# A change to a kernel

A Trainium2 kernel in Tile. Each change is traced through the code before it is run; then its result is given, and at the end why.

## The inputs

From the reference program:

~~~python
D_MODEL = 1024
BATCH = 1
SEQ = 256
DEPTH = 2
CTX_LEN = 256
GRID_W = 64
EPS = 1e-6
NEG = -1e30
LB_FLOOR = 1e-30
ML_HEADS = 4
ML_HD = 96
ML_W = ML_HEADS * ML_HD
ML_CHUNK = 64
M_INIT = -1e30
HG_HEADS = 4
HG_DV = 64
HG_DK = 128
HG_W = HG_HEADS * HG_DV
HG_FW = HG_HEADS * HG_DK
HG_CHUNK = 32
DA_HEADS = 4
DA_HD = 48
DA_VD = 2 * DA_HD
DA_W = DA_HEADS * DA_VD
Q_BLOCK = 128
ROPE_BASE = 10000.0
D_MIX = ML_W + HG_W + DA_W
D_FF = ((8 * D_MODEL + 3 * 256 - 1) // (3 * 256)) * 256
IN_SIZES = (ML_W, ML_W, ML_W, ML_W, 2 * ML_HEADS, 2 * ML_HEADS,
            HG_FW, 2 * HG_FW, HG_W, HG_W,
            2 * DA_HEADS * DA_HD, 2 * DA_HEADS * DA_HD, DA_W)
D_IN = sum(IN_SIZES)
kernel_name = 'hybrid_mlstm_hgrn2_diffattn_dit_block'
_drawn_inputs = setup_inputs
def setup_inputs(seed: int = 0) -> dict:
    key = jax.random.key(seed)
    ks = jax.random.split(key, 24)
    f32 = jnp.float32
    L = DEPTH
    D = D_MODEL
    def nrm(k, shape, s):
        return s * jax.random.normal(k, shape, f32)
    return {
        'x': nrm(ks[0], (BATCH, SEQ, D), 1.0),
        'c': nrm(ks[1], (BATCH, D), 1.0),
        'ctx': nrm(ks[2], (BATCH, CTX_LEN, D), 1.0),
        'c_ctx': nrm(ks[3], (D,), 1.0),
        'w_ada': nrm(ks[4], (L, D, 6 * D), 0.5 * D ** -0.5),
        'b_ada': nrm(ks[5], (L, 6 * D), 0.02),
        'g_pre_mix': 1.0 + nrm(ks[6], (L, D), 0.1),
        'g_post_mix': 1.0 + nrm(ks[7], (L, D), 0.1),
        'g_pre_ffn': 1.0 + nrm(ks[8], (L, D), 0.1),
        'g_post_ffn': 1.0 + nrm(ks[9], (L, D), 0.1),
        'w_in': nrm(ks[10], (L, D, D_IN), D ** -0.5),
        'b_in': nrm(ks[11], (L, D_IN), 0.02),
        'w_out': nrm(ks[12], (L, D_MIX, D), D_MIX ** -0.5),
        'ml_f_bias': jnp.linspace(3.0, 6.0, 2 * ML_HEADS, dtype=f32)[None] + nrm(ks[13], (L, 2 * ML_HEADS), 0.1),
        'ml_norm': 1.0 + nrm(ks[14], (L, ML_W), 0.1),
        'hg_lb': nrm(ks[15], (L, 2 * HG_FW), 1.0),
        'hg_norm': 1.0 + nrm(ks[16], (L, HG_W), 0.1),
        'da_lambda': nrm(ks[17], (L, 4, DA_HD), 0.1),
        'da_norm': 1.0 + nrm(ks[18], (L, DA_VD), 0.1),
        'w_ffn_gate': nrm(ks[19], (L, D, D_FF), D ** -0.5),
        'w_ffn_up': nrm(ks[20], (L, D, D_FF), D ** -0.5),
        'w_ffn_down': nrm(ks[21], (L, D_FF, D), D_FF ** -0.5),
    }
def setup_inputs(seed=0):
    import zlib
    import numpy as np
    out = dict(_drawn_inputs(seed))
    spreads = {}
    factors = {}
    for name, (base, spread) in spreads.items():
        noise = np.random.default_rng([zlib.crc32(name.encode()), seed]).standard_normal(out[name].shape)
        drawn = base * np.exp(spread * noise) if base else spread * noise
        out[name] = jnp.asarray(drawn.astype(out[name].dtype))
    for name, factor in factors.items():
        out[name] = (out[name] * factor).astype(out[name].dtype)
    return out
~~~

## The kernel

This version passes the check below. Parts that the changes do not touch are left out, as marked.

~~~python
import math
from contextlib import ExitStack
import numpy as np
import concourse.bass as bass
import concourse.tile as tile
from concourse import mybir
from concourse.masks import make_identity
from concourse._compat import with_exitstack
F32 = mybir.dt.float32
F32R = mybir.dt.float32r
U8 = mybir.dt.uint8
BF16 = mybir.dt.bfloat16
AF = mybir.ActivationFunctionType
ALU = mybir.AluOpType
AX = mybir.AxisListType
P = 128
D = 1024
KD = D // P
DEPTH = 2
EPS = 1e-6
NEG = -1e30
FLOOR = 1e-30
DFF = 2816
ML_H, ML_D = 4, 96
HG_H, HG_V = 4, 64
DA_H, DA_D, DA_V = 4, 48, 96
GRID_W = 64
O_MLQ, O_MLV, O_MLO, O_MLI = 0, 768, 1152, 1536
O_HGQ, O_HGF, O_HGV = 1552, 2064, 3088
O_DAQ, O_DAV = 3600, 4368
C_U, C_L, C_J, C_COS, C_SIN, C_N = 0, 128, 256, 384, 432, 480
LEVELS = (1, 2, 4, 8, 16, 32, 64)
SMALL = 5
def const_table():
# ... lines 35 to 40 left out
    row = np.repeat(np.arange(n // GRID_W), GRID_W).astype(np.float32)
    col = np.tile(np.arange(GRID_W), n // GRID_W).astype(np.float32)
# ... lines 43 to 49 left out
def mask_table():
    s, t = np.arange(P)[:, None], np.arange(P)[None, :]
    m = [((s % 32) // (2 * lv) == t // (2 * lv)) & ((s % 32) // lv != t // lv) for lv in LEVELS[:SMALL]]
    return np.concatenate([x[:, :32] for x in m], axis=1).astype(np.float32)
def vap(base, off, dims):
    return bass.AP(tensor=base.tensor, offset=base.offset + off,
                   ap=[list(base.ap[0])] + [list(d) for d in dims])
WSP = 2
PK = 7
NPT = 2
NMM = 4
HP1, AHEAD, CHAIN = 20, 2000, 4000
WARM = (7, 0, 10, 0, 2, 4, 6, 3)
NAH = 2
KPOOL = (0, 1, 0, 0, 0, 0, 0)
def lockstep(*gens):
    gens = list(gens)
    while gens:
        for g in list(gens):
            try:
                next(g)
            except StopIteration:
                gens.remove(g)
@with_exitstack
def dit_block(ctx: ExitStack, tc: tile.TileContext, x, c, ctx_in, c_ctx, w_ada, b_ada, g_pre_mix,
# ... lines 75 to 77 left out
    V, S, G, PE, SY = nc.vector, nc.scalar, nc.gpsimd, nc.tensor, nc.sync
    pool = lambda name, bufs=1, **kw: ctx.enter_context(tc.tile_pool(name=name, bufs=bufs, **kw))
# ... lines 80 to 82 left out
    hp = pool("hp")
    yp = pool("yp")
    wp = pool("wp")
    sm = pool("sm", 2)
# ... lines 87 to 93 left out
    def nm(s):
        uid[0] += 1
        return f"{s}_{uid[0]}"
    def pst(shape, mm=False):
        if mm:
            return psm.tile(shape, F32, tag="mm", name=nm("mm"))
        return psx.tile(shape, F32, tag="mx", name=nm("mx"))
    r128 = lambda a: a.rearrange("(k p) -> k p", p=P)
    early = ExitStack()
    ep = early.enter_context(tc.tile_pool(name="early", bufs=1, reuse_waits="tile"))
    rowA = ep.tile([40, P], F32, tag="rows", name="rowA")
    aw0 = ep.tile([P, KD, 2, P], F32, tag="aw", name=nm("aw"), bufs=4)
    def load_aw(aw, k, i):
        SY.dma_start(out=aw[:, :, i, :], in_=w_ada[0, :, i * D + k * P:i * D + (k + 1) * P].rearrange("(k p) n -> p k n", p=P))
# ... lines 108 to 112 left out
    R = [None] * 4
    def load_rows():
        for t in range(4):
            R[t] = res.tile([P, D], F32, tag=f"R{t}", name=nm("R"))
            SY.dma_start(out=R[t], in_=(ctx_in if t < 2 else x)[0, (t % 2) * P:(t % 2 + 1) * P, :])
    load_rows()
    ident = const.tile([P, P], F32, tag="ident", name="ident")
    make_identity(nc, ident)
    acc0 = [pst([P, 512], mm=i < NMM) for i in range(4)]
    def warm(n):
        for _ in range(n):
            PE.matmul(acc0[3][:, :P], lhsT=ident, rhs=ident, start=True, stop=True, skip_group_check=True)
    warm(WARM[0])
    with tc.high_priority(offset=AHEAD):
# ... lines 127 to 129 left out
        cc = const.tile([P, 40], F32, tag="cc", name="cc")
        V.tensor_copy(cc, prow[:, 0:40])
        sig = const.tile([P, 16], F32, tag="sig", name="sig")
        S.activation(sig, cc[:, 0:16], AF.Sigmoid)
        csil = const.tile([P, KD, 32], F32, tag="csil", name="csil")
# ... lines 135 to 137 left out
    esel = const.tile([P, 2, 32], F32, tag="esel", name="esel")
# ... lines 139 to 141 left out
    mhalf = const.tile([P, 16], F32, tag="mhalf", name="mhalf")
    V.memset(mhalf, -0.5)
    adaC, ggd = {}, {}
    ADA_COLS = ((0, D), (2 * D,), (3 * D, 4 * D), (5 * D,))
    def ada_group(l, g, place):
# ... lines 147 to 149 left out
        ba = par.tile([P, 512], F32, tag="ba", name=nm("ba"))
# ... lines 151 to 155 left out
        def load(i, k):
            raw = wp.tile([P, D], F32, tag="araw", name=nm("araw"), bufs=2)
            SY.dma_start(out=raw, in_=w_ada[l, k * P:(k + 1) * P, c01[i]:c01[i] + D])
            return raw
# ... lines 160 to 174 left out
        ps = psa.tile([P, 512], F32, tag="ada", name=nm("ada"))
# ... lines 176 to 180 left out
        if g % 2:
            gp = par.tile([64, 512], F32, tag="gp", name=nm("gp"))
# ... lines 183 to 186 left out
            gd = drp.tile([2, D], F32, tag=f"gd{l}{g}", name=nm("gd"))
# ... lines 188 to 190 left out
        else:
# ... lines 192 to 194 left out
            cm = par.tile([P, 4, 4, 2], F32, tag=f"adaC{g}", name=nm("adaC"))
# ... lines 196 to 200 left out
    def ada_step():
        pace[0] += 1
        if pending and pace[0] % pace[1] == 0:
            try:
                next(pending[0])
            except StopIteration:
                pending.pop(0)
                ada_step_now()
    def ada_step_now():
        if pending:
            try:
                next(pending[0])
            except StopIteration:
                pending.pop(0)
                ada_step_now()
    def ada_flush():
        while pending:
            ada_step_now()
    def wload(srcs, hold=None, eng=None):
        tot = sum(src.shape[1] for src in srcs)
        dims = [P, 4, 256] if tot <= 256 else [P, 2, 512]
        raw = wp.tile(dims, F32, tag="wraw", name=nm("wraw"), bufs=3)
        if hold is not None:
            hi, lo = hold
        else:
            hi = wp.tile(dims, F32R, tag="whi", name=nm("whi"), bufs=2)
            lo = wp.tile(dims, F32R, tag="wlo", name=nm("wlo"), bufs=2)
        n = 0
        for src in srcs:
            nk, w = src.shape[0] // P, src.shape[1]
            SY.dma_start(out=raw[:, :nk, n:n + w], in_=src.rearrange("(k p) n -> p k n", p=P))
            n += w
        with tc.high_priority(offset=AHEAD):
            S.copy(hi[:, :nk, :n], raw[:, :nk, :n])
            (eng or V).tensor_tensor(lo[:, :nk, :n], raw[:, :nk, :n], hi[:, :nk, :n], op=ALU.subtract)
        return hi, lo
    def mm(ps, lhs, rhs, first, last):
        PE.matmul(ps, lhsT=lhs, rhs=rhs, start=first, stop=last, skip_group_check=True)
    def upper(ps, blk, act, t, first):
        hi, _, ks = blk
        for kk, k in enumerate(ks):
            mm(ps, act(0, k, t), hi[:, kk], first and kk == 0, False)
            mm(ps, act(1, k, t), hi[:, kk], False, False)
    def lower(ps, blk, act, t, last):
        _, lo, ks = blk
        for kk, k in enumerate(ks):
            mm(ps, act(0, k, t), lo[:, kk], False, last and k == ks[-1])
    def blocks_of(srcs, holds=None):
        k0 = 0
        for si, pieces in enumerate(srcs):
            nk, n = pieces[0].shape[0] // P, sum(p.shape[-1] for p in pieces)
            hi, lo = wload(pieces, holds and holds[si])
            yield hi[:, :, :n], lo[:, :, :n], range(k0, k0 + nk)
            k0 += nk
    def gemm_tm(srcs, act, tiles, evac, pre=None):
        n = sum(p.shape[-1] for p in srcs[0])
        tiles = list(tiles)
        wide = n > 256
        bank = lambda t: t if wide else t // 2
        banks = {b: pst([P, 512] if wide else [P, 2, 256], mm=True) for b in sorted({bank(t) for t in tiles})}
        dst = lambda t: banks[t][:, :n] if wide else banks[bank(t)][:, t % 2, :n]
        new = lambda t: wide or t - 1 not in tiles or t % 2 == 0
        for si, blk in enumerate(blocks_of(srcs)):
            end = si == len(srcs) - 1
            if pre is not None and end:
                pre()
            if wide and end:
                for t in tiles:
                    upper(dst(t), blk, act, t, si == 0)
                    lower(dst(t), blk, act, t, True)
                    evac([t], dst(t))
            else:
                for t in tiles:
                    upper(dst(t), blk, act, t, si == 0 and new(t))
                for t in tiles:
                    lower(dst(t), blk, act, t, end)
            ada_step()
        if not wide:
            for tb, b in banks.items():
                tt = [t for t in tiles if bank(t) == tb]
                evac(tt, b[:, tt[0] % 2:tt[-1] % 2 + 1, :n])
    def gemm_bt(cols, act, tiles, evac):
        blks = [list(blocks_of(srcs, holds)) for srcs, holds in cols]
        for t in tiles:
            for ci, bl in enumerate(blks):
                ps = pst([P, 512], mm=True)
                for blk in bl:
                    upper(ps, blk, act, t, blk is bl[0])
                for blk in bl:
                    lower(ps, blk, act, t, blk is bl[-1])
                evac(ci, t, ps)
    def gemm_cm(srcs, t0, t1, evac):
        n = srcs[0][0].shape[-1]
        banks = [pst([P, 512], mm=True) for _ in range(n // P)]
        k0 = 0
        for si, pieces in enumerate(srcs):
            nk = pieces[0].shape[0] // P
            hi, lo = wload(pieces)
            end = si == len(srcs) - 1
            for cb, b in enumerate(banks):
                for kk in range(nk):
                    w = hi[:, kk, cb * P:(cb + 1) * P]
                    mm(b[:, :t1 - t0], w, hT[0][:, k0 + kk, t0:t1], si == 0 and kk == 0, False)
                    mm(b[:, :t1 - t0], w, hT[1][:, k0 + kk, t0:t1], False, False)
            for cb, b in enumerate(banks):
                for kk in range(nk):
                    mm(b[:, :t1 - t0], lo[:, kk, cb * P:(cb + 1) * P], hT[0][:, k0 + kk, t0:t1], False, end and kk == nk - 1)
            k0 += nk
            ada_step()
        for cb, b in enumerate(banks):
            evac(cb, b[:, :t1 - t0])
    def w_src(w, c0, n):
        return [[w[kh * 512:(kh + 1) * 512, c0:c0 + n]] for kh in range(2)]
    def mod_cols(l, which):
        cm = adaC[l, 2 * which]
        gk = "gpm" if which == 0 else "gpf"
        gsrc = cols[:, pos[gk, l]:pos[gk, l] + 8]
        u = par.tile([P, 2, KD], F32, tag=f"u{which}", name=nm("u"))
        for r in range(2):
            V.scalar_tensor_tensor(
                out=u[:, r, :].rearrange("p (j c) -> p j c", j=2),
                in0=cm[:, :, 2:4, r].rearrange("p c j -> p j c"), scalar=1.0,
                in1=gsrc.rearrange("p (j c) -> p j c", j=2),
                op0=ALU.add, op1=ALU.mult)
        return (lambda r, k: u[:, r, k:k + 1]), (lambda r, k: cm[:, k % 4, k // 4, r:r + 1])
    def rstd(ss, n, width):
        o = sm.tile([P, 4], F32, tag="rstd", name=nm("rstd"), bufs=8)
        G.tensor_scalar(o[:, :width], ss, 1.0 / n, EPS, ALU.mult, ALU.add)
        G.tensor_tensor(o[:, :width], o[:, :width], mhalf[:, :width], op=ALU.pow)
        return o[:, :width]
    hT = [hp.tile([P, KD, 512], F32R, tag=f"hT{i}", name=f"hT{i}") for i in range(2)]
    hact = lambda i, k, t: hT[i][:, k, t * P:(t + 1) * P]
    def norm_rows(t, xn):
        ss = sm.tile([P, 1], F32, tag="ss", name=nm("ss"), bufs=4)
        S.activation(xn, R[t], AF.Square, accum_out=ss)
        rs = rstd(ss, D, 1)
        V.tensor_scalar_mul(xn, R[t], rs)
        return xn
    def norm_scr(p_, tag, bufs=1):
        a = p_.tile([P, 4, 768], F32, tag=tag, name=nm("nsc"), bufs=bufs)
        return vap(a, 0, [[D, 2], [1, D]]), vap(a, 2 * D, [[512, 2], [256, 2], [1, 256]])
    def norm_T(u, s, hf, scr, xs=None, ahead=True):
        r = 1 if hf == 0 else 0
        xn, hs = scr
# ... lines 345 to 348 left out
        for i in range(2):
            for kp in range(nah):
                for kk in range(2):
                    PE.transpose(pts[kp][:, kk, i, :], xs[i][:, (2 * kp + kk) * P:(2 * kp + kk + 1) * P], ident)
        for kp in range(KD // 2):
            if kp < nah:
                pt = pts[kp]
            else:
                pt = pst([P, 2, 2, P])
                for kk in range(2):
                    for i in range(2):
                        PE.transpose(pt[:, kk, i, :], xs[i][:, (2 * kp + kk) * P:(2 * kp + kk + 1) * P], ident)
            h = hs[:, kp % 2]
            for kk in range(2):
                k = 2 * kp + kk
                src = pt[:, kk].rearrange("p a b -> p (a b)")
                if kk == 0:
                    S.activation(h[:, kk], src, AF.Identity, bias=s(r, k), scale=u(r, k))
                else:
                    V.tensor_scalar(h[:, kk], src, u(r, k), s(r, k), ALU.mult, ALU.add)
            sl = slice(hf * 256, hf * 256 + 256)
            S.copy(hT[0][:, 2 * kp:2 * kp + 2, sl], h)
            V.tensor_sub(hT[1][:, 2 * kp:2 * kp + 2, sl], h, hT[0][:, 2 * kp:2 * kp + 2, sl])
    def post_norm(t, Z, zss, out=None):
        s1 = sm.tile([P, 1], F32, tag="ss", name=nm("ss"), bufs=4)
        V.tensor_scalar(zss, zss, 1.0 / D, EPS, ALU.mult, ALU.add, accum_out=s1)
        rs = sm.tile([P, 1], F32, tag="rstd", name=nm("rstd"), bufs=8)
        G.tensor_tensor(rs, s1, mhalf[:, :1], op=ALU.pow)
        for c_ in (slice(0, D),) if out is None else (slice(0, D // 2), slice(D // 2, D)):
            V.scalar_tensor_tensor(out=R[t][:, c_], in0=Z[:, c_], scalar=rs, in1=R[t][:, c_], op0=ALU.mult, op1=ALU.add)
            if out is not None:
                SY.dma_start(out=out[0, (t - 2) * P:(t - 1) * P, c_], in_=R[t][:, c_])
    def gate_rows(l, which, r, p_):
        t = p_.tile([P, D], F32, tag=f"gg{r}", name=nm("gg"))
        G.dma_start(out=t, in_=ggd[l, which][r].partition_broadcast(P))
        return t
# ... lines 385 to 387 left out
    b1 = const.tile([P, KD], F32, tag="b1", name="b1")
    V.tensor_scalar_add(b1, cc[:, 32:40], 1.0)
    ars, w0s = {}, {}
    def first_mod(k):
        aw = aw0
        if k > 0:
            aw = ep.tile([P, KD, 2, P], F32, tag="aw", name=nm("aw"), bufs=4)
# ... lines 395 to 398 left out
        ps = psa.tile([P, 256], F32, tag="ada", name=nm("ada"))
        for i in range(2):
            for j in range(4):
                PE.matmul(ps[32 * j:32 * j + 32, :], lhsT=csil[:, 2 * j + i, :],
                          rhs=aw[:, 2 * j + i].rearrange("p a b -> p (a b)"), start=i == 0, stop=i == 1, skip_group_check=True)
        ars[k] = ep.tile([P, 2, P], F32, tag="ar", name=nm("ar"), bufs=2)
        with tc.high_priority(offset=AHEAD):
            V.tensor_copy(ars[k], ps.rearrange("p (a b) -> p a b", a=2))
    def first_norm(k):
# ... lines 408 to 412 left out
        us = ep.tile([P, 3, 2], F32, tag="us", name=nm("us"), bufs=4)
        V.reduce_sum(us[:, 0:2], vap(pt, 0, [[P, 2], [1, 2], [32, 4]]), axis=AX.X)
        V.tensor_scalar(us[:, 2], us[:, 1], b1[:, k:k + 1], cc[:, 16 + k:17 + k], ALU.add, ALU.mult)
        V.tensor_scalar_add(us[:, 0], us[:, 0], cc[:, 24 + k:25 + k])
# ... lines 417 to 421 left out
        h = ep.tile([P, 4, P], F32, tag="h0", name=nm("h0"), bufs=2)
# ... lines 423 to 428 left out
    def first_product(k):
        hi, lo = (w[:, k % 2, :N0] for w in w0s[k // 2])
        if k == 0:
            warm(WARM[7])
        for t in range(4):
            mm(acc0[t][:, :N0], hact(0, k, t), hi, k == 0, False)
            mm(acc0[t][:, :N0], hact(0, k, t), lo, False, False)
        for t in range(4):
            mm(acc0[t][:, :N0], hact(1, k, t), hi, False, k == KD - 1)
    for k in range(KD + 2):
        if k < KD:
            first_mod(k)
        if k == PK:
            b0_first = vap(stg.tile([P, 4, 768], F32, tag="qk", name=nm("b0")), 0, [[1, 512]])
# ... lines 443 to 446 left out
            rows = ep.tile([P, P], F32, tag="prow", name="rows")
# ... lines 448 to 455 left out
            ct = const.tile([P, C_N], F32, tag="ct", name="ct")
            SY.dma_start(out=ct, in_=ctab)
            lmask = const.tile([P, 32 * SMALL], U8, tag="lmask", name="lmask")
            lmf = ep.tile([P, 32 * SMALL], F32, tag="lmf", name="lmf")
            SY.dma_start(out=lmf, in_=mtab)
        if k == 0:
            xn = ep.tile([P, 4, D], F32, tag="xn", name="xn")
# ... lines 463 to 472 left out
    cols = const.tile([P, P], F32, tag="cols", name="cols")
    V.tensor_copy(cols, prow)
    col = lambda key, i=0: cols[:, pos[key] + i:pos[key] + i + 1]
    ones = const.tile([P, P], F32, tag="ones", name="ones")
    G.memset(ones, 1.0)
    ident2 = const.tile([P, 64], F32R, tag="ident2", name="ident2")
    V.tensor_tensor(ident2, ident[:, 0:64], ident[:, 64:128], op=ALU.add)
    Um, Lm, Jm = (ct[:, o:o + P] for o in (C_U, C_L, C_J))
    lbt = const.tile([P, 8, 8], F32, tag="lbt", name="lbt")
# ... lines 482 to 494 left out
    for l in range(DEPTH):
        full = l == 0
# ... lines 497 to 500 left out
        if full:
            turn = [0]
            def place0(kinds):
                turn[0] ^= 2
                return {r: res.tile([P, D], F32, tag=f"R{turn[0] + r}", name=nm("acc")) for r in kinds}
            pending += [ada_group(0, g, place0) for g in (1, 2)]
        mst = ExitStack()
        Y = {t: yp.tile([P, D], F32, tag=f"Y{t}", name=nm("Y")) for t in qt}
        mix = mst.enter_context(tc.tile_pool(name=f"mix{l}", bufs=1, reuse_waits="tile"))
        class Bias:
            def __init__(self, parts, p_=None):
                self.parts, self.row, self.pool = parts, None, p_
            def load(self):
                if self.row is None:
                    if self.pool is None:
                        self.row = mix.tile([P, 256], F32, tag="brow", name=nm("brow"), bufs=2)
                    else:
                        self.row = self.pool.tile([P, 512], F32, tag="brow", name=nm("brow"))
                    o = 0
                    for p in self.parts:
                        SY.dma_start(out=self.row[:, o:o + p.shape[-1]], in_=p.partition_broadcast(P))
                        o += p.shape[-1]
            def __getitem__(self, sl):
                return self.row[sl]
            def over(self, a, b, n):
                return self.row[:, a:b].unsqueeze(1).to_broadcast([P, n, b - a])
        def head_norm(src, tiles, d, y0, gain, act):
            n = len(tiles)
            sq = mix.tile([P, 4, ML_D], F32, tag="hsq", name=nm("hsq"), bufs=1)[:, :n, :d]
            ss = sm.tile([P, 4], F32, tag="hss", name=nm("hss"), bufs=4)
            if act:
                for i in range(n):
                    S.activation(sq[:, i], src[:, i], AF.Square, accum_out=ss[:, i:i + 1])
            else:
                V.tensor_mul(sq, src, src)
                V.reduce_sum(ss[:, :n], sq, axis=AX.X)
            rs = rstd(ss[:, :n], d, n)
            for i, t in enumerate(tiles):
                yv = Y[t][:, y0:y0 + d]
                V.scalar_tensor_tensor(out=yv, in0=src[:, i], scalar=rs[:, i:i + 1], in1=yv if gain is None else gain,
                                       op0=ALU.mult, op1=ALU.mult)
        Vda = mix.tile([P, 4, 384], F32, tag="Vda", name=nm("Vda"))
        Vml = mix.tile([P, 4, ML_H, ML_D + 1], F32, tag="Vml", name=nm("Vml"))
        G.memset(Vml[:, :, :, ML_D:ML_D + 1], 1.0)
        gt = mix.tile([P, 4, 16], F32, tag="gt", name=nm("gt"))
        Fs = mix.tile([P, 4, 2, 4], F32, tag="Fs", name=nm("Fs"))
        gpd = mix.tile([P, 4, 2, 32], F32, tag="gpd", name=nm("gpd"))
        Mr = mix.tile([64, 512], F32, tag="Mr", name=nm("Mr"))
        Mp = mix.tile([P, 512], F32R, tag="Mp", name=nm("Mp"))
        en = mix.tile([P, 4, 2, 4], F32, tag="en", name=nm("en"))
        hst = ExitStack()
        hg = hst.enter_context(tc.tile_pool(name=f"hg{l}", bufs=1, reuse_waits="tile"))
        Vhg = hg.tile([P, 4, 256], F32, tag="Vhg", name=nm("Vhg"))
# ... lines 554 to 556 left out
        def b0_load():
            if l > 0:
                b0.load()
            G.tensor_tensor(b0[:, 136:144], b0[:, 136:144], b0[:, 400:408], op=ALU.add)
        def ev_first(tt, ps):
            for dst, c0, n in ((Vda[:, tt[0], 256:384], 0, 128), (gt[:, tt[0], :], 128, 16), (Vhg[:, tt[0], :], 144, 256)):
                V.tensor_tensor(dst, ps[:, c0:c0 + n], b0[:, c0:c0 + n], op=ALU.add)
# ... lines 564 to 572 left out
        def ml_gates():
            lf = hg.tile([P, 4, 8], F32, tag="lf", name=nm("lf"))
            tmp = hg.tile([P, 4, 8], F32, tag="lft", name=nm("lft"))
# ... lines 576 to 580 left out
            ls = hg.tile([P, 4, 8], F32, tag="ls", name=nm("ls"))
# ... lines 582 to 600 left out
            cma = hg.tile([64, 512], F32, tag="cma", name=nm("cma"))
            cmb = hg.tile([64, 512], F32, tag="cmb", name=nm("cmb"))
# ... lines 603 to 614 left out
        Ohg = hg.tile([P, 4, 256], F32, tag="Ohg", name=nm("Ohg"))
        Fh, Kh, Qh = {}, {}, {}
        nbf = const.tile([P, 8], F32, tag=f"nbf{l}", name=f"nbf{l}")
        G.tensor_scalar(nbf, cols[:, pos["bqf", l] + 4:pos["bqf", l] + 12], -1.0, 0.0, ALU.mult, ALU.add)
        def hg_proj(hpair):
            for dd in range(2):
                def ev_f(cb, ps, dd=dd):
                    h = 2 * hpair + cb
                    if dd == 0:
                        Fh[h] = hg.tile([P, 2, 512], F32, tag="Fh", name=nm("Fh"), bufs=2)
                        Kh[h] = hg.tile([P, 2, 512], F32, tag="Kh", name=nm("Kh"), bufs=2)
# ... lines 626 to 635 left out
            def ev_q(cb, ps):
                h = 2 * hpair + cb
                Qh[h] = hg.tile([P, 512], F32, tag="Qraw", name=nm("Qraw"), bufs=2)
                S.activation(Qh[h][:, q0:], ps, AF.Sigmoid, bias=col(("bqf", l), h))
                V.scalar_tensor_tensor(out=Qh[h][:, q0:], in0=ps, scalar=col(("bqf", l), h), in1=Qh[h][:, q0:],
                                       op0=ALU.add, op1=ALU.mult)
            gemm_cm(w_src(w_in[l], O_HGQ + hpair * 256, 256), q0, 512, ev_q)
        nt = len(qt)
        def hg_mix(h):
            F_, K_, q_ = Fh[h], Kh[h], Qh[h]
            Q = hg.tile([P, 2, 512], F32, tag="Qd", name=nm("Qd"), bufs=2)
            ks = hg.tile([P, 512], F32, tag="Ck", name=nm("ksum"), bufs=2)
            att = hg.tile([P, 4, P], F32, tag="att", name=nm("att"), bufs=2)
            V.tensor_tensor(ks[:, q0:], K_[:, 0, q0:], K_[:, 1, q0:], op=ALU.add)
            atd = hg.tile([P, 4, 32], F32, tag="atd", name=nm("atd"), bufs=2)
# ... lines 651 to 659 left out
            T = F_
            for li, m in enumerate(LEVELS):
                n = 512 // m
                C = hg.tile([P, 512], F32, tag="Ck", name=nm("Ck"), bufs=2)
# ... lines 664 to 696 left out
                T2 = hg.tile([P, 2, n // 2], F32, tag=f"T{li % 2}{h % 2}", name=nm("T"))
                V.tensor_tensor(T2, vap(T, 0, [[n, 2], [2, n // 2]]), vap(T, 1, [[n, 2], [2, n // 2]]), op=ALU.mult)
                T = T2
                yield
            odd = h % 2
            att2 = hg.tile([P, 512], F32, tag="Ck" if odd else "att2", name=nm("att2"), bufs=1 + odd).rearrange("p (a b) -> p a b", a=4)
# ... lines 703 to 715 left out
            att3 = hg.tile([P, 512], F32, tag="Ck" if odd else "att3", name=nm("att3"), bufs=1 + odd).rearrange("p (a b) -> p a b", a=2)
# ... lines 717 to 723 left out
        def hg_out(h0):
# ... lines 725 to 731 left out
            oT = hg.tile([P, 2, 512], F32, tag="Qd", name=nm("oT"), bufs=2)[:, 0, :]
            S.copy(oT[:, q0:], po[:, q0:])
            pt = pst([P, 4, P])
            for t in qt:
                PE.transpose(pt[:, t, :], oT[:, t * P:(t + 1) * P], ident)
            S.copy(Ohg[:, qt[0]:, h0 * HG_V:(h0 + 2) * HG_V], pt[:, qt[0]:])
        hg_proj(0)
        ml_gates()
# ... lines 740 to 742 left out
        def ev_g(tt, ps):
            for i, t in enumerate(tt):
                g_ = Y[t][:, 384:640]
                V.tensor_add(g_, ps[:, i], bg[:, :])
                sg = hg.tile([P, 256], F32, tag="sgt", name=nm("sgt"), bufs=1)
                S.activation(sg, g_, AF.Sigmoid)
                V.tensor_mul(g_, g_, sg)
        hg_proj(1)
        gemm_tm(w_src(w_in[l], O_HGV + 256, 256), hact, qt, ev_g, pre=bg.load)
        lockstep(hg_mix(2), hg_mix(3))
        hg_out(2)
        for h in range(HG_H):
            head_norm(Ohg[:, qt[0]:, h * HG_V:(h + 1) * HG_V], qt, HG_V, 384 + h * HG_V, None, False)
        hst.close()
        def add_bias(dst, w, nb, bb):
            return lambda tt, ps: V.tensor_tensor(dst[:, tt[0]:tt[-1] + 1, w:w + nb], ps[:, :, :nb],
                                                  bb.over(0, nb, len(tt)), op=ALU.add)
        qk = stg.tile([P, 4, 768], F32, tag="qk", name=nm("qk"))
        for i in range(3):
            bb = Bias([b_in[l, O_DAQ + i * 256:O_DAQ + (i + 1) * 256]])
            gemm_tm(w_src(w_in[l], O_DAQ + i * 256, 256), hact, qt if i == 0 else range(4), add_bias(qk, i * 256, 256, bb), pre=bb.load)
        bb = Bias([b_in[l, O_DAV:O_DAV + 256]])
        gemm_tm(w_src(w_in[l], O_DAV, 256), hact, range(4), add_bias(Vda, 0, 256, bb), pre=bb.load)
        wst = ExitStack()
        mlw = wst.enter_context(tc.tile_pool(name=f"mlw{l}", bufs=1, reuse_waits="tile"))
        dst_ = ExitStack()
        da = dst_.enter_context(tc.tile_pool(name=f"da{l}", bufs=1, reuse_waits="tile"))
        lv = da.tile([P, 4, DA_D], F32, tag="lv", name=nm("lv"))
        G.dma_start(out=lv, in_=da_lambda[l].rearrange("a d -> (a d)").partition_broadcast(P))
        dgain = da.tile([P, DA_V], F32, tag="dgain", name=nm("dgain"))
        G.dma_start(out=dgain, in_=da_norm[l].partition_broadcast(P))
        G.tensor_scalar(dgain, dgain, 1.0 - lam_init, 0.0, ALU.mult, ALU.add)
        lp = da.tile([P, 2, DA_D], F32, tag="lp", name=nm("lp"))
        V.tensor_mul(lp, lv[:, 0::2, :], lv[:, 1::2, :])
        lm = da.tile([P, 4], F32, tag="lm", name=nm("lm"))
        V.reduce_sum(lm[:, 0:2], lp, axis=AX.X)
        S.activation(lm[:, 0:2], lm[:, 0:2], AF.Exp)
        V.tensor_sub(lm[:, 2:3], lm[:, 1:2], lm[:, 0:1])
        V.tensor_scalar_add(lm[:, 3:4], lm[:, 2:3], -lam_init)
        qkT = [da.tile([P, 4, 512], F32, tag=f"qkT{i}", name=nm("qkT")) for i in range(2)]
        for t in range(4):
            pad = da.tile([P, 16, 64], F32, tag="e", name=nm("pad"), bufs=2)
            G.memset(pad[:, :, DA_D:64], 0.0)
            u0_ = 0 if t in qt else 8
            if t < 2:
                G.tensor_scalar(pad[:, u0_:, 0:DA_D], qk[:, t, u0_ * DA_D:768].rearrange("p (u d) -> p u d", d=DA_D),
                                1.0, 0.0, ALU.mult, ALU.add)
            else:
                src = qk[:, t, :].rearrange("p (u a b e) -> p u a b e", u=16, a=2, b=2)
                dv = pad[:, :, 0:DA_D].rearrange("p u (a b e) -> p u a b e", a=2, b=2)
                tab = lambda o: ct[:, o + 24 * (t - 2):o + 24 * (t - 2) + 24].rearrange(
                    "p (a e) -> p a e", a=2).unsqueeze(1).to_broadcast([P, 16, 2, 12])
                cs, sn = tab(C_COS), tab(C_SIN)
                ra = da.tile([P, 16, 2, 12], F32, tag="ra", name=nm("ra"), bufs=1)
# ... lines 797 to 800 left out
                ra = da.tile([P, 16, 2, 12], F32, tag="ra", name=nm("ra"), bufs=1)
                V.tensor_tensor(dv[:, :, :, 1, :], x1, sn, op=ALU.mult)
                V.tensor_tensor(ra, x2, cs, op=ALU.mult)
                V.tensor_tensor(dv[:, :, :, 1, :], dv[:, :, :, 1, :], ra, op=ALU.add)
            for i in range(2):
                if i == 0 and t not in qt:
                    continue
                pt = pst([P, 4, P])
                for pr_ in range(4):
                    PE.transpose(pt[:, pr_, :], pad[:, i * 8 + 2 * pr_:i * 8 + 2 * pr_ + 2, :].rearrange("p u d -> p (u d)"), ident)
                S.copy(qkT[i][:, :, t * P:(t + 1) * P], pt)
        sc = DA_D ** -0.5
        def da_tile(t):
            nk = 512 if t >= 2 else 256
            n_ = nk // P
            for h in range(DA_H):
                mx = sm.tile([P, 8], F32, tag="damx", name=nm("damx"), bufs=4)
                pp = []
                for j in range(2):
                    ps = pst([P, 512])
                    PE.matmul(ps[:, :nk], lhsT=qkT[0][64 * j:64 * j + DA_D, h, t * P:(t + 1) * P],
                              rhs=qkT[1][64 * j:64 * j + DA_D, h, :nk], start=True, stop=True)
                    V.reduce_max(mx[:, j:j + 1], ps[:, :nk], axis=AX.X)
                    pp.append(ps)
                V.tensor_scalar_mul(mx[:, 2:4], mx[:, 0:2], -sc)
                e = da.tile([P, 2, 512], F32, tag="e", name=nm("e"), bufs=2)
                for j in range(2):
                    S.activation(e[:, j, :nk], pp[j][:, :nk], AF.Exp, bias=mx[:, 2 + j:3 + j], scale=sc, accum_out=mx[:, 4 + j:5 + j])
                yield
                V.reciprocal(mx[:, 6:8], mx[:, 4:6])
                V.tensor_mul(mx[:, 7:8], mx[:, 7:8], lm[:, 3:4])
                a = e[:, 0]
                V.tensor_scalar_mul(a[:, :nk], a[:, :nk], mx[:, 6:7])
                V.scalar_tensor_tensor(out=a[:, :nk], in0=e[:, 1, :nk], scalar=mx[:, 7:8], in1=a[:, :nk], op0=ALU.mult, op1=ALU.add)
                pt = pst([P, 4, P])
                for kt in range(n_):
                    PE.transpose(pt[:, kt, :], a[:, kt * P:(kt + 1) * P], ident)
                aT = da.tile([P, 4, P], F32, tag="aT", name=nm("aT"), bufs=2)
                S.copy(aT[:, :n_], pt[:, :n_])
                yield
                po = pst([P, DA_V])
                for kt in range(n_):
                    PE.matmul(po, lhsT=aT[:, kt, :], rhs=Vda[:, kt, h * DA_V:(h + 1) * DA_V],
                              start=kt == 0, stop=kt == n_ - 1)
                Oda = da.tile([P, 1, DA_V], F32, tag="Oda", name=nm("Oda"), bufs=2)
                S.copy(Oda[:, 0], po)
                head_norm(Oda, (t,), DA_V, 640 + h * DA_V, dgain, True)
                yield
        fwd = lambda s_, lo, hi: [(max(s_ * P, lo), hi)]
        rev = lambda s_, lo, hi: [(max(a, lo), min(b, hi)) for a, b in
                                  {0: [(0, 128), (256, 512)], 1: [(0, 512)], 2: [(256, 384)], 3: [(256, 512)]}[s_]]
        Ws = {}
        def ml_W(h, hf):
            lo, hi = hf * 256, hf * 256 + 256
            W = Ws[h, hf] = {}
            for d_ in range(2):
                c_ = 32 * d_ + h
                pm = pst([P, 256])
                PE.matmul(pm, lhsT=ident2[:, c_:c_ + 1].to_broadcast([P, P]), rhs=Mp[:, lo:hi], start=True, stop=True)
                for s_ in range(2 * hf + 2):
                    rng = [(a, b) for a, b in (rev if d_ else fwd)(s_, lo, hi) if b > a]
                    if not rng:
                        continue
                    a0 = min(a for a, _ in rng)
                    Dt = mlw.tile([P, max(b for _, b in rng) - a0], F32, tag=f"W{d_}{s_ if hf else ((0, 3), (2, 0))[d_][s_]}",
                                  name=nm("Dt"), bufs=ML_H)
                    W[d_, s_] = Dt, rng, a0
                    for a, b in rng:
                        S.activation(Dt[:, a - a0:b - a0], pm[:, a - lo:b - lo], AF.Exp, bias=gpd[:, s_, d_, h:h + 1], scale=-1.0)
                    a = s_ * P - a0
                    if s_ >= 2 * hf:
# ... lines 872 to 875 left out
        def chain(*gens):
            for g in gens:
                yield from g
        def spaced(gen, n):
            for _ in gen:
                for _ in range(n):
                    yield
        w_all = spaced(chain(*[ml_W(h, 1) for h in range(ML_H)]), WSP)
        if full:
            lockstep(chain(da_tile(2), da_tile(0)), chain(da_tile(3), da_tile(1)), w_all)
        else:
            lockstep(da_tile(2), da_tile(3), w_all)
        for i in range(3):
            bb = Bias([b_in[l, O_MLV + i * 256:O_MLV + (i + 1) * 256]])
            def ev_vo(tt, ps, i=i, bb=bb):
                c_ = 0
                while c_ < 256:
                    a = i * 256 + c_
                    if a < 384:
                        h, o = divmod(a, ML_D)
                        w = min(ML_D - o, 256 - c_, 384 - a)
                        V.tensor_tensor(Vml[:, tt[0]:tt[-1] + 1, h, o:o + w], ps[:, :, c_:c_ + w],
                                        bb.over(c_, c_ + w, len(tt)), op=ALU.add)
                    else:
                        w = 256 - c_
# ... lines 901 to 905 left out
                    c_ += w
            gemm_tm(w_src(w_in[l], O_MLV + i * 256, 256), hact, range(4) if i < 2 else qt, ev_vo, pre=bb.load)
        mqk = stg.tile([P, 4, 768], F32, tag="qk", name=nm("mqk"))
        for i in range(3):
            bb = Bias([b_in[l, O_MLQ + i * 256:O_MLQ + (i + 1) * 256]])
            gemm_tm(w_src(w_in[l], O_MLQ + i * 256, 256), hact, qt if i == 0 else range(4), add_bias(mqk, i * 256, 256, bb), pre=bb.load)
        dst_.close()
        gst = ExitStack()
        ggp = gst.enter_context(tc.tile_pool(name=f"gg{l}", bufs=1, side="right", reuse_waits="tile"))
        dst_ = ExitStack()
        ml = dst_.enter_context(tc.tile_pool(name=f"ml{l}", bufs=1, reuse_waits="tile"))
        mTs = {}
        def ml_T(h):
            mT = ml.tile([ML_D, 2, 512], F32, tag="mT", name=nm("mT"), bufs=4)
            mTs[h] = mT
            for i in range(2):
                tt = qt if i == 0 else range(4)
                pt = pst([P, 4, P])
                for t in tt:
                    PE.transpose(pt[:ML_D, t, :], mqk[:, t, i * 384 + h * ML_D:i * 384 + (h + 1) * ML_D], ident)
                t0 = tt[0]
                src = pt[:ML_D, t0:, :].rearrange("p a b -> p (a b)")
                if i == 0:
                    S.copy(mT[:, 0, t0 * P:], src)
                else:
                    S.mul(mT[:, 1, :], src, ML_D ** -0.5)
        def ml_half(h, hf):
            mT = mTs[h]
            lo, hi = hf * 256, hf * 256 + 256
            W = Ws.pop((h, hf))
# ... lines 936 to 951 left out
            rd = sm.tile([P, 2, 2], F32, tag="rd", name=nm("rd"), bufs=4)
# ... lines 953 to 956 left out
            Oml = ml.tile([P, 2, ML_D], F32, tag="Oml", name=nm("Oml"), bufs=4)
# ... lines 958 to 963 left out
        gcol = par.tile([P, KD], F32, tag="gcol", name=nm("gcol"))
# ... lines 965 to 981 left out
        zbank = {}
        def out_mm(t, cb, w, k0, upper, first, last):
            ps = zbank[t, cb // 2][:, cb % 2]
            for kk in range(4):
                mm(ps, hact(0, k0 + kk, t), w[:, kk], first and cb % 2 == kk == 0, last and kk == 3)
                if upper:
                    mm(ps, hact(1, k0 + kk, t), w[:, kk], False, False)
        def ev_z(t, j):
            ps = zbank[t, j].rearrange("p a b -> p (a b)")
            cs_ = slice(j * 512, (j + 1) * 512)
            V.tensor_mul(Z[t][:, cs_], ps, gg1[0 if t >= 2 else 1][:, cs_])
            sq = sm.tile([P, 512], BF16, tag="sqz", name=nm("sqz"), bufs=1)
            S.activation(sq, ps, AF.Square, accum_out=zss[t][:, j:j + 1])
        def out_first(hf):
            tt_ = (2 * hf, 2 * hf + 1)
            for t in tt_:
                for j in range(2):
                    zbank[t, j] = pst([P, 2, 256], mm=True)
            for cb in range(4):
                hi, lo = wload([w_out[l, 512:1024, cb * 256:(cb + 1) * 256]])
                for t in tt_:
                    out_mm(t, cb, hi, 4, True, True, False)
                for t in tt_:
                    out_mm(t, cb, lo, 4, False, False, False)
        def out_rest(hf):
            tt_ = (2 * hf, 2 * hf + 1)
            for t in tt_:
                Z[t] = yp.tile([P, D], F32, tag=f"Y{t}", name=nm("Z"))
                zss[t] = sm.tile([P, 2], F32, tag=f"zss{t}", name=nm("zss"))
            ws = {}
            for cb in range(4):
                hi, lo = ws[cb] = wload([w_out[l, 0:512, cb * 256:(cb + 1) * 256]])
                if full or cb < 2:
                    for t in tt_:
                        out_mm(t, cb, hi, 0, True, False, False)
                    for t in tt_:
                        out_mm(t, cb, lo, 0, False, False, True)
                        if cb % 2:
                            ev_z(t, cb // 2)
            if not full:
                for t in tt_:
                    for i in range(2):
                        for cb in (2, 3):
                            out_mm(t, cb, ws[cb][i], 0, i == 0, False, i == 1)
                    with tc.high_priority(offset=CHAIN):
                        ev_z(t, 1)
                        post_norm(t, Z[t], zss[t])
        ada_flush()
        if full:
            load_rows()
        for h in range(ML_H):
            ml_T(h)
        if full:
            gg1 = {r: gate_rows(l, 0, r, ggp) for r in (0, 1)}
            y_T(1, (2, 3))
# ... lines 1037 to 1052 left out
        if l + 1 < DEPTH:
            accq = stg.tile([P, 4, 768], F32, tag="qk", name=nm("accq"))
            turn1 = [0]
            def place1(kinds):
                turn1[0] ^= 1
                if turn1[0]:
                    return {r: vap(accq, D * r, [[1, D]]) for r in kinds}
                return {r: ff.tile([P, D], F32, tag="acc", name=nm("acc")) if r else vap(accq, 2 * D, [[1, D]]) for r in kinds}
            pending += [ada_group(l, 3, place1)] + [ada_group(l + 1, g, place1) for g in range(4)]
        with tc.tile_pool(name=f"ff{l}", bufs=1, reuse_waits="tile") as ff:
# ... lines 1063 to 1065 left out
            for hf in halves:
                scr = norm_scr(ff, "nsc")
                if full:
                    for t in (2 * hf, 2 * hf + 1):
                        post_norm(t, Z[t], zss[t])
                    norm_T(u1, s1_, hf, scr, ahead=False)
                else:
                    with tc.high_priority(offset=CHAIN):
                        norm_T(u1, s1_, hf, scr)
            Z = {t: yp.tile([P, D], F32, tag=f"Y{t}", name=nm("Z")) for t in qt}
            zss = {t: sm.tile([P, 2], F32, tag=f"zss{t}", name=nm("zss")) for t in qt}
            groups = [(0, 8), (8, 8), (16, 6)]
            for gi, (c0, ncb) in enumerate(groups):
                GT = {}
                if gi == len(groups) - 1:
                    gg = {r: gate_rows(l, 1, r, ggp) for r in ((0, 1) if full else (0,))}
                alloc = lambda: [ff.tile([P, 2, 512], F32R, tag=f"GT{i}", name=nm("GT"), bufs=4) for i in range(2)]
                blocks = [(cp, q0, 512) for cp in range(ncb // 2)]
                if full and gi == 0:
                    blocks = [(cp, a, a + 256) for a in (256, 0) for cp in range(NPT)] + blocks[NPT:]
                for cp, a, b in blocks:
                    cc_ = (c0 + 2 * cp) * P
                    if cp not in GT:
                        GT[cp] = alloc()
                    n = b - a
                    sgs = {}
                    def ev_gate(cb, ps):
                        sg = ff.tile([P, 512], F32, tag="sg", name=nm("sg"), bufs=3)
                        S.activation(sg[:, :n], ps, AF.Silu)
                        sgs[cb] = sg
                    def ev_up(cb, ps, cp=cp):
                        sg = sgs[cb]
                        V.tensor_mul(sg[:, :n], sg[:, :n], ps)
                        S.copy(GT[cp][0][:, cb, a:b], sg[:, :n])
                        V.tensor_sub(GT[cp][1][:, cb, a:b], sg[:, :n], GT[cp][0][:, cb, a:b])
                    gemm_cm(w_src(w_gate[l], cc_, 256), a, b, ev_gate)
                    gemm_cm(w_src(w_up[l], cc_, 256), a, b, ev_up)
                last = gi == len(groups) - 1
                if last and l + 1 < DEPTH:
                    ada_flush()
                    u0, s0 = mod_cols(l + 1, 0)
                gact = lambda i, k, t: GT[k // 2][i][:, k % 2, t * P:(t + 1) * P]
                def d_src(cb):
                    return [[w_down[l, (c0 + k) * P:(c0 + k + 2) * P, cb * 512:(cb + 1) * 512]] for k in range(0, ncb, 2)]
                def ev_d(t, ps, cb):
                    cs_ = slice(cb * 512, (cb + 1) * 512)
                    zs = Z[t][:, cs_]
                    if gi == 0:
                        V.tensor_copy(zs, ps)
                    else:
                        V.tensor_add(zs, zs, ps)
                    if last:
                        sq = sm.tile([P, 512], BF16, tag="sqz", name=nm("sqz"), bufs=1)
                        S.activation(sq, zs, AF.Square, accum_out=zss[t][:, cb:cb + 1])
                        (V if cb else G).tensor_tensor(zs, zs, gg[1 if t < 2 else 0][:, cs_], op=ALU.mult)
                for tt_ in ([(0, 1), (2, 3)] if last and full else [qt]):
                    for cb in range(2):
                        if last and cb:
                            hold = [ff.tile([P, 2, 512], F32R, tag=f"GT{i}", name=nm("wh"), bufs=4) for i in range(2)]
# ... lines 1125 to 1127 left out
                    if last:
                        with tc.high_priority(offset=CHAIN):
                            for t in tt_:
                                post_norm(t, Z[t], zss[t], out if l == DEPTH - 1 else None)
                            if l + 1 < DEPTH and tt_[0] == 0:
                                norm_T(u0, s0, 0, norm_scr(ff, "nsc"))
                            elif l + 1 < DEPTH:
                                scr = norm_scr(stg, "qk")
                                xs = [norm_rows(t, scr[0][:, t - 2]) for t in tt_]
                                def late_norm(u=u0, s=s0, scr=scr, xs=xs):
                                    with tc.high_priority(offset=CHAIN):
                                        norm_T(u, s, 1, scr, xs)
        gst.close()
_INS = ['x', 'c', 'ctx', 'c_ctx', 'w_ada', 'b_ada', 'g_pre_mix', 'g_post_mix', 'g_pre_ffn', 'g_post_ffn',
        'w_in', 'b_in', 'w_out', 'ml_f_bias', 'ml_norm', 'hg_lb', 'hg_norm', 'da_lambda', 'da_norm',
        'w_ffn_gate', 'w_ffn_up', 'w_ffn_down']
def kernel(**inputs):
    import concourse.bacc as _bacc
    from concourse.bass_utils import run_bass_kernel_spmd as _run
    nc = _bacc.Bacc("TRN2", target_bir_lowering=False, num_devices=1)
    arrays, args = {}, []
    named = [(n, np.ascontiguousarray(np.asarray(inputs[n]))) for n in _INS]
    named += [("ctab", const_table()), ("mtab", mask_table())]
    for name, a in named:
        arrays[f"in_{name}_dram"] = a
        args.append(nc.dram_tensor(f"in_{name}_dram", a.shape, mybir.dt.from_np(a.dtype), kind="ExternalInput").ap())
    args.append(nc.dram_tensor("out_0_dram", (1, 256, D), F32, kind="ExternalOutput").ap())
# ... lines 1155 to 1159 left out
~~~

## The check

Each version is built for the chip and then run in the instruction-level simulator with its race detector on. The run must end, and the outputs must be finite and agree with the reference within bounds. A version can fail by a data race, a semaphore race, a deadlock, NaN or inf, wrong values, a read of memory that it has not written, or a refusal by the build. The simulator fills memory that was never written with NaN and refuses most reads of bytes that still belong to an earlier tile. Tile gives a tile its slot at its first write; tiles of one tag take their slots in the order in which the code first writes them, while other ready work may be reordered; a deadlock over slots is found when the kernel is built.

## Change 1, to the kernel above

~~~diff
--- before.py
+++ after.py
@@ -289,7 +289,7 @@
                 for blk in bl:
                     lower(ps, blk, act, t, blk is bl[-1])
                 evac(ci, t, ps)
-    def gemm_cm(srcs, t0, t1, evac):
+    def gemm_cm(srcs, t0, t1, evac, pair=False):
         n = srcs[0][0].shape[-1]
         banks = [pst([P, 512], mm=True) for _ in range(n // P)]
         k0 = 0
@@ -300,6 +300,9 @@
             for cb, b in enumerate(banks):
                 for kk in range(nk):
                     w = hi[:, kk, cb * P:(cb + 1) * P]
+                    if pair:
+                        mm(b.rearrange("p (a b) -> p a b", a=2), w, hTa[:, :, k0 + kk, t0:t1], si == 0 and kk == 0, False)
+                        continue
                     mm(b[:, :t1 - t0], w, hT[0][:, k0 + kk, t0:t1], si == 0 and kk == 0, False)
                     mm(b[:, :t1 - t0], w, hT[1][:, k0 + kk, t0:t1], False, False)
             for cb, b in enumerate(banks):
@@ -308,7 +311,7 @@
             k0 += nk
             ada_step()
         for cb, b in enumerate(banks):
-            evac(cb, b[:, :t1 - t0])
+            evac(cb, b if pair else b[:, :t1 - t0])
     def w_src(w, c0, n):
         return [[w[kh * 512:(kh + 1) * 512, c0:c0 + n]] for kh in range(2)]
     def mod_cols(l, which):
@@ -328,7 +331,8 @@
         G.tensor_scalar(o[:, :width], ss, 1.0 / n, EPS, ALU.mult, ALU.add)
         G.tensor_tensor(o[:, :width], o[:, :width], mhalf[:, :width], op=ALU.pow)
         return o[:, :width]
-    hT = [hp.tile([P, KD, 512], F32R, tag=f"hT{i}", name=f"hT{i}") for i in range(2)]
+    hTa = hp.tile([P, 2, KD, 512], F32R, tag="hT", name="hT")
+    hT = [hTa[:, i] for i in range(2)]
     hact = lambda i, k, t: hT[i][:, k, t * P:(t + 1) * P]
     def norm_rows(t, xn):
         ss = sm.tile([P, 1], F32, tag="ss", name=nm("ss"), bufs=4)
@@ -814,23 +818,21 @@
             nk = 512 if t >= 2 else 256
             n_ = nk // P
             for h in range(DA_H):
-                mx = sm.tile([P, 8], F32, tag="damx", name=nm("damx"), bufs=4)
-                pp = []
+                mx = sm.tile([P, 8], F32, tag="damx", name=nm("damx"), bufs=6)
+                pp = [pst([P, 512]) for _ in range(2)]
+                pv = [p_[:, :nk] for p_ in pp]
                 for j in range(2):
-                    ps = pst([P, 512])
-                    PE.matmul(ps[:, :nk], lhsT=qkT[0][64 * j:64 * j + DA_D, h, t * P:(t + 1) * P],
+                    PE.matmul(pv[j], lhsT=qkT[0][64 * j:64 * j + DA_D, h, t * P:(t + 1) * P],
                               rhs=qkT[1][64 * j:64 * j + DA_D, h, :nk], start=True, stop=True)
-                    V.reduce_max(mx[:, j:j + 1], ps[:, :nk], axis=AX.X)
-                    pp.append(ps)
+                    V.reduce_max(mx[:, j:j + 1], pv[j], axis=AX.X)
                 V.tensor_scalar_mul(mx[:, 2:4], mx[:, 0:2], -sc)
                 e = da.tile([P, 2, 512], F32, tag="e", name=nm("e"), bufs=2)
                 for j in range(2):
-                    S.activation(e[:, j, :nk], pp[j][:, :nk], AF.Exp, bias=mx[:, 2 + j:3 + j], scale=sc, accum_out=mx[:, 4 + j:5 + j])
+                    S.activation(e[:, j, :nk], pv[j], AF.Exp, bias=mx[:, 2 + j:3 + j], scale=sc, accum_out=mx[:, 4 + j:5 + j])
                 yield
                 V.reciprocal(mx[:, 6:8], mx[:, 4:6])
-                V.tensor_mul(mx[:, 7:8], mx[:, 7:8], lm[:, 3:4])
+                V.scalar_tensor_tensor(out=mx[:, 7:8], in0=mx[:, 7:8], scalar=mx[:, 4:5], in1=lm[:, 3:4], op0=ALU.mult, op1=ALU.mult)
                 a = e[:, 0]
-                V.tensor_scalar_mul(a[:, :nk], a[:, :nk], mx[:, 6:7])
                 V.scalar_tensor_tensor(out=a[:, :nk], in0=e[:, 1, :nk], scalar=mx[:, 7:8], in1=a[:, :nk], op0=ALU.mult, op1=ALU.add)
                 pt = pst([P, 4, P])
                 for kt in range(n_):
@@ -843,7 +845,7 @@
                     PE.matmul(po, lhsT=aT[:, kt, :], rhs=Vda[:, kt, h * DA_V:(h + 1) * DA_V],
                               start=kt == 0, stop=kt == n_ - 1)
                 Oda = da.tile([P, 1, DA_V], F32, tag="Oda", name=nm("Oda"), bufs=2)
-                S.copy(Oda[:, 0], po)
+                S.activation(Oda[:, 0], po, AF.Copy, scale=mx[:, 6:7])
                 head_norm(Oda, (t,), DA_V, 640 + h * DA_V, dgain, True)
                 yield
         fwd = lambda s_, lo, hi: [(max(s_ * P, lo), hi)]
@@ -1091,15 +1093,25 @@
                     sgs = {}
                     def ev_gate(cb, ps):
                         sg = ff.tile([P, 512], F32, tag="sg", name=nm("sg"), bufs=3)
-                        S.activation(sg[:, :n], ps, AF.Silu)
+                        if full:
+                            S.activation(sg[:, :n], ps, AF.Silu)
+                        else:
+                            S.copy(sg[:, n:], ps[:, n:])
+                            V.tensor_tensor(sg[:, :n], ps[:, :n], sg[:, n:], op=ALU.add)
+                            S.activation(sg[:, :n], sg[:, :n], AF.Silu)
                         sgs[cb] = sg
                     def ev_up(cb, ps, cp=cp):
                         sg = sgs[cb]
-                        V.tensor_mul(sg[:, :n], sg[:, :n], ps)
+                        if full:
+                            V.tensor_mul(sg[:, :n], sg[:, :n], ps)
+                        else:
+                            S.copy(sg[:, n:], ps[:, n:])
+                            V.tensor_tensor(sg[:, n:], ps[:, :n], sg[:, n:], op=ALU.add)
+                            V.tensor_mul(sg[:, :n], sg[:, :n], sg[:, n:])
                         S.copy(GT[cp][0][:, cb, a:b], sg[:, :n])
                         V.tensor_sub(GT[cp][1][:, cb, a:b], sg[:, :n], GT[cp][0][:, cb, a:b])
-                    gemm_cm(w_src(w_gate[l], cc_, 256), a, b, ev_gate)
-                    gemm_cm(w_src(w_up[l], cc_, 256), a, b, ev_up)
+                    gemm_cm(w_src(w_gate[l], cc_, 256), a, b, ev_gate, pair=not full)
+                    gemm_cm(w_src(w_up[l], cc_, 256), a, b, ev_up, pair=not full)
                 last = gi == len(groups) - 1
                 if last and l + 1 < DEPTH:
                     ada_flush()
~~~

### Trace

**Step 1. Hunks in order.**
- (a) `gemm_cm` gains `pair=False`. With `pair`, one matmul takes `hTa[:, :, k0 + kk, t0:t1]` and writes the whole "mm" bank as `[P, 2, 256]`. The evacuation gets the whole bank.
- (b) `hT0` and `hT1` become one tile `hTa [P, 2, KD, 512]` in pool `hp`, tag "hT". `hT[i]` is the view `hTa[:, i]`.
- (c) `da_tile`: "damx" goes from 4 to 6 bufs, both "mx" banks are named up front, and the normalisation by 1/s0 moves from `a` to the copy of `po`. Column 7 of `mx` gets a factor `mx[:, 4:5]`.
- (d) `ev_gate` and `ev_up` in layer 1 add the two halves of the bank through `sg[:, n:]`. Both calls pass `pair=not full`.

**Step 2. Shapes of the paired matmul.** For which t0, t1 does it run? Only for `not full`, so l = 1. There `blocks = [(cp, q0, 512) ...]`; the extra 256-wide split needs `full and gi == 0`. The assignment of `q0` is in a left-out part. The passing layer-1 code computes tiles 2 and 3 (`lockstep(da_tile(2), da_tile(3), w_all)`), Y exists only for `qt`, and the head norm uses `Ohg[:, qt[0]:...]` beside `[:, q0:]`, so `q0` = 256. Then t1 - t0 = 256, the moving operand is [128, 2, 256], and the output is [128, 2, 256] = 512 fp32 = 2048 bytes, one bank. The Trainium skill's PSUM page allows one bank and 512 columns, so the size is legal. Moving and stationary are both F32R, as before. The partition comes from dim 0; the step between halves is KD*512 = 4096 elements inside the partition row of `hTa`, which has 8192 elements. The last access, k = 7, second half, ends at 4096 + 7*512 + 512 = 8192, inside the tile.

**Step 3. Accumulation bits.** Does any column lose or gain a partial sum? Trip si = 0, kk = 0: `start` true, the bank's bits are cleared and all 512 columns written: columns 0..255 hold w_hi·h_hi, 256..511 hold w_hi·h_lo. Trips kk = 1..3: start false, all columns add. Then the `lo` loop adds w_lo·h_hi into `b[:, :256]`, with start false. Trip si = 1: kk = 0..3 has k = 4..7, start false, again added; the `lo` loop ends with `stop` at kk = 3. The two values of `cb` use different banks, so one start does not clear the other. Sum of halves = w_hi·h_hi + w_lo·h_hi + w_hi·h_lo, the same three products as the old path.

**Step 4. Missing stop.** Columns 256..511 never see `stop=True`. Does that matter? The PSUM page states that `last_mm` behaves as flag 0 and has no observable effect on the chip, and that a synchronised read of a partial sum is allowed. `mm` passes `skip_group_check=True`. No printed line makes a read depend on the stop; a small uncertainty about the simulator remains.

**Step 5. The paired evacuation.** `sg` is [P, 512], n = b - a = 256. In `ev_gate`, `S.copy(sg[:, n:], ps[:, n:])` writes columns 256..511 from PSUM columns 256..511. `V.tensor_tensor(sg[:, :n], ps[:, :n], sg[:, n:])` has a single PSUM input and writes the other half. Silu then runs in place on 0..255. Everything read was written. In `ev_up`, the same copy overwrites `sg[:, n:]`, V adds `ps[:, :n]` in place there, then multiplies into `sg[:, :n]`. That gives silu(gate)*up. In the full layer the branch keeps the old text and `ps` is `b[:, :t1 - t0]`.

Name check: `n` inside these functions is the block's width, not `gemm_cm`'s local 256; the evacuations run before the next block changes it. Both happen to be 256 in layer 1 anyway.

**Step 6. Bank collision in that evacuation.** ScalarE and VectorE both read the same bank and quadrants, and the PSUM page counts reads against reads as collisions. Are they ordered? V reads `sg[:, n:]`, which S writes, so V waits for S's completion. In `ev_up` the same read-after-write holds. Overwriting `sg[:, n:]` after V's read in `ev_gate` is a tracked write-after-read; moreover the Silu between them waits on V. The next matmul into the slot waits for the readers through the tile release. Closed by the operand `sg[:, n:]` itself.

**Step 7. sg slots.** Three bufs; per block, two tiles (cb 0 and 1) live from gate to up. The third goes to the next block. Each is last read by the `V.tensor_sub` of its own `ev_up`. First-write order is unchanged except that the first writer is the S copy. No slot is awaited by its own holder.

**Step 8. The merged hT.** Who writes the bytes read as `hTa`? `norm_T` writes `hT[0][:, 2*kp:2*kp+2, sl]` and `hT[1][...]` with sl = 256..512 for hf = 1, kp = 0..3. That covers k = 0..7 in both halves for the tokens read. The views belong to the same tile, so the dependency of the paired matmul on both writers is seen. Size: 2*8*512*4 = 32768 bytes, equal to two tiles of 16384; no growth. `hTa` is bound before any call of `gemm_cm`. Parts of `norm_T` and all of `y_T` are left out; their uses through `hT[i]` keep meaning if they index as the printed lines do. Could one tile create a cycle? Its slot is never rotated (one tile, one buf), so no slot wait arises; data edges follow program order.

**Step 9. The attention algebra.** Take h = 0, t = 2, nk = 512. Columns: 0,1 maxima; 2,3 scaled negatives; 4,5 sums s0, s1; 6,7 reciprocals. New column 7 = (1/s1)*s0*lm. Then a = e0 + e1*lm*s0/s1. After transposes and the product with `Vda`, `scale=mx[:, 6:7]` multiplies by 1/s0: e0/s0 + lm*e1/s1, the old value. The scale is one value per partition; the partitions of `po` are the query tokens, and so are those of `mx`. Range: each sum holds a term near 1 and at most 512 terms, so s0/s1 stays within about 512; no overflow. For t = 0, nk = 256 the same holds with n_ = 2.

**Step 10. Operand legality.** `scalar_tensor_tensor` with out and in0 both `mx[:, 7:8]`, a [P, 1] fp32 scalar and in1 `lm[:, 3:4]`, all starting at partition 0: same quadrant. `S.activation(..., AF.Copy, scale=mx[:, 6:7])` reads PSUM and writes SBUF. The ScalarE page permits a `[128,1]` pointer scale for ACTIVATE; the tables page says Copy gets its own operand handling without details. No bias pointer is given, so this stays a small risk rather than a fault.

**Step 11. Lifetime of mx and the banks.** `mx` is now read two yields later, at the copy of `po`. Two generators run, each holding one live `mx` and starting the next head only after that copy: two live, six slots. Growth is two slots of 32 bytes, 64 bytes. The "mx" banks: `pp` is named earlier, but a slot is taken at the first write, and the sequence stays matmul 0, reduce, matmul 1, reduce. The two V reductions and two S exponentials on a bank remain chained: each exponential needs `mx[:, 2:4]`, which follows both reductions.

**Step 12. Weighing.** No fault follows. The riskiest new access is the read of `ps[:, n:]`: its bytes are written by the start matmul over all 512 columns, and the S and V reads of that bank are chained by `sg[:, n:]`. Residual doubts are the absent stop on the upper half, under `skip_group_check=True`, and the pointer scale with Copy. The forecast is that the version passes.

Verdict before the run: it passes the check (chance of passing: 88 in 100).

### Result

The version passed the check. It also gave the right result on a Trainium2 chip.

## Why change 1 passed

A near version failed with a data race:

~~~text
PsumBankConflict: PSUM bank conflict (core 0): PE WRITE(mx_540_3218) and the earlier PE WRITE(mx_540_3218) both use PSUM bank 5, partitions 0-31, and nothing orders them: the earlier instruction is PE instruction #1941 and engine PE is only synchronized with PE instructions through #1912. PSUM collision: two Tensor Engine matmuls from different row tiles (stationary operands at SBUF partitions 0 and 64, tiling mode 64x128) write the same PSUM bank quadrant (partitions 0-127 and 0-127) without ordering. The PE array runs different row tiles of one tiling mode concurrently; on trn2 this is NRT error 1004 (PSUM_COLLISION) at 4 or more fp32 columns per matmul and silently wrong sums at 1-2 colum [cut]
~~~

From that version to this one:

~~~diff
--- before.py
+++ after.py
@@ -820,13 +820,10 @@
             for h in range(DA_H):
                 mx = sm.tile([P, 8], F32, tag="damx", name=nm("damx"), bufs=6)
-                pp = [pst([P, 512]) for _ in range(2)] if nk > 256 else [pst([P, 2, 256])]
-                pv = [pp[j][:, :] if nk > 256 else pp[0][:, j] for j in range(2)]
+                pp = [pst([P, 512]) for _ in range(2)]
+                pv = [p_[:, :nk] for p_ in pp]
                 for j in range(2):
                     PE.matmul(pv[j], lhsT=qkT[0][64 * j:64 * j + DA_D, h, t * P:(t + 1) * P],
-                              rhs=qkT[1][64 * j:64 * j + DA_D, h, :nk], start=True, stop=True, skip_group_check=True)
-                    if nk > 256:
-                        V.reduce_max(mx[:, j:j + 1], pv[j], axis=AX.X)
-                if nk <= 256:
-                    V.reduce_max(mx[:, 0:2], pp[0], axis=AX.X)
+                              rhs=qkT[1][64 * j:64 * j + DA_D, h, :nk], start=True, stop=True)
+                    V.reduce_max(mx[:, j:j + 1], pv[j], axis=AX.X)
                 V.tensor_scalar_mul(mx[:, 2:4], mx[:, 0:2], -sc)
                 e = da.tile([P, 2, 512], F32, tag="e", name=nm("e"), bufs=2)
~~~

The easiest place to break is the score pair in `da_tile`. The operands start at `64 * j`, so j = 0 and j = 1 are different row tiles, at SBUF partitions 0 and 64.

The PSUM page and the message state the rule: TensorE writes from different row tiles of one tiling mode into one bank and quadrant must be ordered. Tile gives two TensorE instructions queue order only, which is not enough across row tiles.

The near version, for `nk` of 256, put both 256-column results into the halves of one `pst([P, 2, 256])`, with one `V.reduce_max` after both. Nothing ordered the second matmul behind the first, and the message names that pair: `PE WRITE(mx_540_3218)` twice, bank 5, stationary operands at 0 and 64.

This version keeps `pp = [pst([P, 512]) for _ in range(2)]`. Two live tiles never share a bank, so each row tile writes its own, as in the earlier passing kernel.

The paired matmul in `gemm_cm` is safe for another reason. Its operands span 128 partitions, so there is one row tile. Its start write covers all 512 columns, and the later products add to the columns they belong to. In the layer-1 evacuation, `sg[:, n:]` orders the ScalarE read of the bank before the VectorE read.

The trace in hindsight. The forecast was right, but the risk the near run exposes was never weighed. Steps 3, 5 and 6 carry the paired product. Step 11 looks at the "mx" banks and stops at slot order and the V and S reads; it never asks whether the matmuls at partitions 0 and 64 share a bank.

Step 11 is also false in "The two V reductions and two S exponentials on a bank": each bank has one reduction and one exponential.

The result settles, for this kernel in the simulator and on the chip, step 4's missing stop and step 10's per-partition scale with `AF.Copy`. Step 2 inferred `q0` = 256, and step 8 left `y_T` and parts of `norm_T` open; those lines are still not printed.

To carry over. When matmuls whose stationary operands start at different partitions (here 0 and 64) have their PSUM outputs packed or moved, check that each row tile still has its own bank or that something orders the writes. Program order on TensorE does not.
